# A change to a kernel

A Trainium2 kernel in raw Bass. Each change is traced through the code before it is run; then its result is given, and at the end why.

## The inputs

From the reference program:

~~~python
D_MODEL = 1024
BATCH = 1
SEQ = 256
DEPTH = 1
D_MIX = D_MODEL
MOBA_HEADS = 8
MOBA_HEAD_DIM = 64
MOBA_WIDTH = MOBA_HEADS * MOBA_HEAD_DIM
MOBA_BLOCK = 256
MOBA_TOPK = 3
MOBA_QCHUNK = 128
ROPE_THETA = 500000.0
ROPE_DIM = MOBA_HEAD_DIM // 4
DN_HEADS = 4
DN_KEY_DIM = 128
DN_VAL_DIM = 128
DN_QK_WIDTH = DN_HEADS * DN_KEY_DIM
DN_WIDTH = DN_HEADS * DN_VAL_DIM
DN_CONV = 4
DN_CONV_CH = 2 * DN_QK_WIDTH + DN_WIDTH
DN_CHUNK = 64
IN_SPLITS = (MOBA_WIDTH, MOBA_WIDTH, MOBA_WIDTH, MOBA_WIDTH,
             DN_QK_WIDTH, DN_QK_WIDTH, DN_WIDTH, DN_WIDTH, DN_HEADS, DN_HEADS)
D_IN = sum(IN_SPLITS)
NORM_EPS = 1e-6
NEG_INF = -1e30
kernel_name = "hymba_moba_gated_deltanet_layer"
_drawn_inputs = setup_inputs
def setup_inputs(seed: int = 0) -> dict:
    key = jax.random.key(seed)
    ks = jax.random.split(key, 12)
    f32 = jnp.float32
    nrm = lambda k_, shape: jax.random.normal(k_, shape, f32)
    x = nrm(ks[0], (BATCH, SEQ, D_MODEL))
    c = nrm(ks[1], (BATCH, D_MODEL))
    ada_w = nrm(ks[2], (DEPTH, D_MODEL, 3 * D_MODEL)) * (0.5 * D_MODEL ** -0.5)
    ada_b = 0.01 * nrm(ks[3], (DEPTH, 3 * D_MODEL))
    pre_norm_w = 1.0 + 0.02 * nrm(ks[4], (DEPTH, D_MODEL))
    post_norm_w = 1.0 + 0.02 * nrm(ks[5], (DEPTH, D_MODEL))
    w_in = nrm(ks[6], (DEPTH, D_MODEL, D_IN)) * D_MODEL ** -0.5
    conv_w = nrm(ks[7], (DEPTH, DN_CONV, DN_CONV_CH)) * DN_CONV ** -0.5
    a_log = jnp.log(jax.random.uniform(ks[8], (DEPTH, DN_HEADS), f32, 1.0, 16.0))
    dt = jnp.exp(jax.random.uniform(ks[9], (DEPTH, DN_HEADS), f32, math.log(0.001), math.log(0.1)))
    dt_bias = dt + jnp.log(-jnp.expm1(-dt))
    dn_norm_w = 1.0 + 0.02 * nrm(ks[10], (DEPTH, DN_VAL_DIM))
    w_out = nrm(ks[11], (DEPTH, D_MIX, D_MODEL)) * D_MIX ** -0.5
    return {"x": x, "c": c, "ada_w": ada_w, "ada_b": ada_b, "pre_norm_w": pre_norm_w,
            "post_norm_w": post_norm_w, "w_in": w_in, "conv_w": conv_w, "a_log": a_log,
            "dt_bias": dt_bias, "dn_norm_w": dn_norm_w, "w_out": w_out}
def setup_inputs(seed=0):
    import zlib
    import numpy as np
    out = dict(_drawn_inputs(seed))
    spreads = {}
    factors = {'ada_b': 4.716, 'pre_norm_w': 6.122, 'post_norm_w': 22.603, 'dn_norm_w': 27.97}
    for name, (base, spread) in spreads.items():
        noise = np.random.default_rng([zlib.crc32(name.encode()), seed]).standard_normal(out[name].shape)
        drawn = base * np.exp(spread * noise) if base else spread * noise
        out[name] = __import__('jax').numpy.asarray(drawn.astype(out[name].dtype))
    for name, factor in factors.items():
        out[name] = (out[name] * factor).astype(out[name].dtype)
    return out
~~~

## The kernel

This version passes the check below. Parts that the changes do not touch are left out, as marked.

~~~python
from contextlib import ExitStack
import numpy as np
import concourse.bass as bass
from concourse import mybir
F32 = mybir.dt.float32
F32R = mybir.dt.float32r
ACT = mybir.ActivationFunctionType
ALU = mybir.AluOpType
AX = mybir.AxisListType
P = 128
D = 1024
S = 256
NT = S // P
NK = D // P
AH, AD = 8, 64
AW = AH * AD
DH, DK = 4, 128
DW = DH * DK
CHUNK = 64
NCH = S // CHUNK
EPS = 1e-6
NTH = NT * DH
MQ, MK, MV, MG = 0, AW, 2 * AW, 3 * AW
DQ, DZ, DBA = 4 * AW, 4 * AW + 3 * DW, 4 * AW + 4 * DW
NQKV = 3 * DW // P
R_C, R_SHIFT, R_SCALE, R_PRE, R_DNW, R_CONV = 0, 8, 16, 24, 32, 33
NROWS = R_CONV + 4 * NQKV
LEVELS = 6
HALF = P // 2
C_ID, C_COS, C_SIN, C_TRI, C_CHK, C_MA, C_MQ, C_CM, C_LV = 0, 128, 384, 640, 768, 896, 1024, 1152, 1408
NCONST = C_LV + LEVELS * HALF
UNIT = 1024
RAW = 5
SPL = 4
N1 = 2 * NK
N2 = 20
N3 = NK
HQ = 3 * DW // 2
GROUPS = [MQ, MK, MG, MV, MQ + 256, MK + 256, MV + 256, MG + 256, DZ, DZ + 256]
def build(nc, x, c, ada_w, ada_b, pre_w, post_w, w_in, conv_w, a_log, dt_bias, dnw, w_out, const, out):
    with ExitStack() as ctx:
        def sb(name, shape, dt=F32, into=ctx):
            return into.enter_context(nc.sbuf_tensor(name, shape, dt))
        def sem(name):
            return ctx.enter_context(nc.semaphore(name))
        bank = [ctx.enter_context(nc.psum_tensor(f"bank{b}", [P, 512], F32)) for b in range(8)]
        cst = sb("cst", [P, NCONST])
        ident = cst[:, C_ID:C_ID + P]
        pcol = sb("pcol", [P, NROWS])
        convh = sb("convh", [P, 4 * NQKV])
        dnwh = sb("dnwh", [P, 1])
        ones = sb("ones", [P, P])
        epsc = sb("epsc", [P, 2])
        sml = sb("sml", [P, 64])
        dab = sb("dab", [P, 8])
        mod_a = sb("mod_a", [P, NK])
        mod_b = sb("mod_b", [P, NK])
# ... lines 58 to 68 left out
        hhi = sb("hhi", [P, NK, S], F32R)
        hlo = sb("hlo", [P, NK, S], F32R)
        raw = sb("raw", [P, RAW, UNIT])
# ... lines 72 to 83 left out
            ada0 = sb("ada0", [P, NK, 512], into=e)
# ... lines 85 to 89 left out
            qkvs = sb("qkvs", [P, NQKV, S], into=e)
            acc = sb("acc", [P, 2, 512], into=e)
# ... lines 92 to 95 left out
        rot = sb("rot", [P, 3, 512])
        pr, pT = sb("pr", [P, 2, 384]), sb("pT", [P, 2, 384])
        with ExitStack() as e:
            xs = sb("xs", [P, NT, D], into=e)
            xn = sb("xn", [P, NT, D], into=e)
            ada1 = sb("ada1", [P, NK, 512], into=e)
            sb("hold_hT", [P, NK, S], into=e)
            cv = sb("cv", [P, NQKV, S], into=e)
        def th_array(name):
            return sb(name, [P, NTH, P])
# ... lines 106 to 112 left out
        on = sb("on", [P, DH, P])
        ada = [ada0, ada1]
# ... lines 115 to 118 left out
        x_loaded = [sem(f"x_loaded{t}") for t in range(NT)]
        ada_loaded = [[sem(f"ada_loaded{s}{h}") for h in range(NK)] for s in range(2)]
        raw_loaded = [sem(f"raw_loaded{s}") for s in range(RAW)]
        dve_step, act_step = sem("dve_step"), sem("act_step")
        pool_init, tt_init, dve_init, prow_turned, pcol_done, c_tanh, sc_done, xms_done, xstd_done, xrstd_done, xn_done, xT_ready, expa_done = map(
            sem, ("pool_init", "tt_init", "dve_init", "prow_turned", "pcol_done", "c_tanh", "sc_done", "xms_done", "xstd_done",
                  "xrstd_done", "xn_done", "xT_ready",
                  "expa_done"))
        acc_done, mod_ready, mod_read, h_done, hhi_done, hlo_done = map(
            sem, ("acc_done", "mod_ready", "mod_read", "h_done", "hhi_done", "hlo_done"))
        hi_done, lo_done, dve_lo_done, unit_done, group_ready = map(sem, ("hi_done", "lo_done", "dve_lo_done", "unit_done", "group_ready"))
        qkv_ready, tap_done, conv_done, ctanh_done, silu_done, sq_done = map(
            sem, ("qkv_ready", "tap_done", "conv_done", "ctanh_done", "silu_done", "sq_done"))
# ... lines 132 to 147 left out
                  "oa_split"))
        gate_acc, gate_ready, gp_done, y_ready, ysq_done, ysum_done, ygate_done, ystd_done, y_done = map(
            sem, ("gate_acc", "gate_ready", "gp_done", "y_ready", "ysq_done", "ysum_done", "ygate_done", "ystd_done", "y_done"))
        def raw_u(n):
            return raw[:, n % RAW, 0:(HQ if n < N1 else UNIT)]
        def split_u(buf, n):
            return buf[:, n % SPL, 0:(HQ if n < N1 else UNIT)]
        def four(b):
            return bank[b][:, :].rearrange("p (h j) -> p h j", h=4)
        def two(b):
            return bank[b][:, :].rearrange("p (a s) -> p a s", a=2)
        def heads(a, t):
            return a[:, t * DH:(t + 1) * DH, :]
        def odd(ap, l):
            return ap.rearrange("p (n two b) -> p n two b", two=2, b=1 << l)[:, :, 1, :]
        def heads_odd(a, t, l):
            return heads(a, t).rearrange("p h (n two b) -> p (h n) two b", two=2, b=1 << l)[:, :, 1, :]
        def halves(b, o):
            return bank[b][:, o:o + DH * HALF].rearrange("p (h j) -> p h j", h=DH)
        def over_cols(ap):
            return ap.unsqueeze(2).to_broadcast([P, DH, P])
        BULK, ATT, YB = [7, 0], [1, 6], [[7, 0], [1, 6]]
        GQK = {0: (qT, 0), 1: (kT, 0), 4: (qT, 2), 5: (kT, 2)}
        GV = {3: 0, 6: 1}
        GG = {2: (gm, 0), 7: (gm, 2), 8: (gz, 0), 9: (gz, 2)}
        ROPES, VS, GATES = sorted(GQK), sorted(GV), sorted(GG)
        QKV_ORDER = [4, 5, 6, 7, 0, 1, 2, 3, 8, 9, 10, 11]
        PAIRS = QKV_ORDER[::2]
        DVE_LO = (13, 15, 16, 19, 22, 25, 28, 31, 34, 37, 40, 43)
        def bank_of_group(u):
            return BULK[u % 2]
        def low_part(n):
            if n in DVE_LO:
                return dve_lo_done, sum(u <= n for u in DVE_LO)
            return lo_done, n + 1 - sum(u <= n for u in DVE_LO)
        def used_up(n):
            if n < N1 - 2:
                return unit_done, n + 1
            if n < N1:
                return qkv_ready, len(PAIRS)
            j = n - N1
            if j < N2:
                return (unit_done, N1 - 2 + j // 2 + 1) if j % 2 == 0 else (group_ready, j // 2 + 1)
            return unit_done, N1 - 2 + N2 // 2 + j - N2 + 1
        block = ctx.enter_context(nc.Block())
        @block.sync
        def _(sp):
            for r0, n, src in ((R_C, 8, c.rearrange("a (r p) -> (a r) p", p=P)),
# ... lines 196 to 198 left out
                               (R_CONV, 4 * NQKV, conv_w.rearrange("a j (i p) -> (a j i) p", p=P))):
                sp.dma_start(prow[r0:r0 + n, :], src).then_inc(prow_loaded, 16)
            sp.dma_start(ident, const[:, C_ID:C_ID + P]).then_inc(ident_loaded, 16)
            def load_ada(q):
                if q >= 2:
                    sp.wait_ge(acc_done, q - 1)
                for k in range(NK):
                    src = ada_w[0, k * P:(k + 1) * P, 0:2 * D].rearrange("p (a n) -> p a n", a=2)[:, :, q * 256:(q + 1) * 256]
                    sp.dma_start(ada[q % 2][:, k, :].rearrange("p (a n) -> p a n", a=2), src).then_inc(ada_loaded[q % 2][k], 16)
            def load_unit(n):
                if n >= RAW:
                    sp.wait_ge(*low_part(n - RAW))
                if n < N1:
                    k, hf = n // 2, n % 2
                    src, dst = w_in[0, k * P:(k + 1) * P, DQ + hf * HQ:DQ + (hf + 1) * HQ], raw_u(n)
                elif n < N1 + N2:
                    u, hf = (n - N1) // 2, (n - N1) % 2
                    src = w_in[0, hf * 4 * P:(hf + 1) * 4 * P, GROUPS[u]:GROUPS[u] + 256].rearrange("(k p) n -> p k n", p=P)
                    dst = raw_u(n).rearrange("p (k n) -> p k n", k=4)
                else:
                    k = n - N1 - N2
                    src, dst = w_out[0, k * P:(k + 1) * P, :], raw_u(n)
                sp.dma_start(dst, src).then_inc(raw_loaded[n % RAW], 16)
            def load_gate(i):
                if i == 0:
                    sp.wait_ge(acc_done, 3)
                else:
                    sp.wait_ge(gate_acc, NK)
                for hf in range(2):
                    src = ada_w[0, 4 * hf * P:(4 * hf + 4) * P, 2 * D + i * 512:2 * D + (i + 1) * 512]
                    sp.dma_start(ada0[:, 4 * hf:4 * hf + 4, :],
                                 src.rearrange("(k p) n -> p k n", p=P)).then_inc(ada_loaded[0][4 * hf], 16)
            def load_constants():
                sp.dma_start(cst[:, C_COS:], const[:, C_COS:]).then_inc(const_loaded, 16)
            def load_gates():
                sp.dma_start(dab[:, 0:4], dt_bias[0].partition_broadcast(P)).then_inc(dab_loaded, 16)
                sp.dma_start(dab[:, 4:8], a_log[0].partition_broadcast(P)).then_inc(dab_loaded, 16)
                sp.dma_start(wba[:, :, :], w_in[0, :, DBA:DBA + 8].rearrange("(k p) n -> p k n", p=P)).then_inc(wba_loaded, 16)
            def load_gate_bias():
                sp.wait_ge(pool_init, 1)
                sp.dma_start(accg[0:1, :], ada_b[:, 2 * D:3 * D]).then_inc(gbias_loaded, 16)
            def load_last():
                sp.wait_ge(gate_acc, 2 * NK)
                sp.dma_start(outb[:, 0, :], post_w[0].partition_broadcast(P)).then_inc(postw_loaded, 16)
                sp.dma_start(xres[:, :, :], x[0].rearrange("(t p) n -> p t n", p=P)).then_inc(xres_loaded, 16)
            load_ada(0)
            load_gate_bias()
            load_unit(0)
            load_unit(1)
            load_ada(1)
            load_unit(2)
            load_unit(3)
            load_unit(4)
            load_ada(2)
            load_unit(5)
            load_unit(6)
            load_unit(7)
            load_unit(8)
            load_ada(3)
            load_unit(9)
            load_unit(10)
            load_gates()
# ... lines 261 to 306 left out
            def lo(n):
                pool.wait_ge(hi_done, n + 1)
                pool.tensor_tensor(split_u(wlo, n), raw_u(n), split_u(whi, n).bitcast(F32), ALU.subtract).then_inc(lo_done, 1)
            def start_inverse():
                pool.wait_ge(hlo_done, 4)
                pool.tensor_copy(tt[:, :, :], ident.unsqueeze(1).to_broadcast([P, NTH, P])).then_inc(tt_init, 1)
            def rope_sin(r):
                pool.wait_ge(const_loaded, 16)
                pool.wait_ge(shuffled, r + 1)
                if r >= 1:
                    pool.wait_ge(rope_done, r)
                pool.tensor_tensor(rot[:, 1, :].rearrange("p (a s) -> p a s", a=2), rot[:, 0, :].rearrange("p (a s) -> p a s", a=2),
                                   cst[:, C_SIN:C_SIN + S].unsqueeze(1).to_broadcast([P, 2, S]), ALU.mult).then_inc(times_sin, 1)
# ... lines 320 to 357 left out
        def _(act):
            steps = [0]
            def link(ins):
                steps[0] += 1
                ins.then_inc(act_step, 1)
                act.wait_ge(act_step, steps[0])
            def hi(n):
                act.wait_ge(raw_loaded[n % RAW], 16 * (n // RAW + 1))
                if n >= SPL:
                    act.wait_ge(*used_up(n - SPL))
                act.activation(split_u(whi, n), raw_u(n), ACT.Copy).then_inc(hi_done, 1)
            for t in range(NT):
                act.dma_start(xs[:, t, :], x[0, t * P:(t + 1) * P, :]).then_inc(x_loaded[t], 16)
            act.wait_ge(pcol_done, 1)
            act.activation(sml[:, 0:8], pcol[:, R_C:R_C + 8], ACT.Tanh, scale=0.5).then_inc(c_tanh, 1)
            for t in range(NT):
                act.wait_ge(x_loaded[t], 16)
                act.activation(xn[:, t, :], xs[:, t, :], ACT.Square, accum_out=sml[:, 16 + t:17 + t]).then_inc(xms_done, 1)
            act.wait_ge(xms_done, 2)
            act.wait_ge(dve_init, 1)
            act.activation(sml[:, 18:20], sml[:, 16:18], ACT.Sqrt, scale=1.0 / D, bias=epsc[:, 0:1]).then_inc(xstd_done, 1)
            act.wait_ge(xrstd_done, 1)
            for t in range(NT):
                act.activation(xn[:, t, :], xs[:, t, :], ACT.Copy, scale=sml[:, 20 + t:21 + t]).then_inc(xn_done, 1)
            def h_hi(q):
                act.wait_ge(h_done, q + 1)
                act.activation(hhi[:, 2 * q:2 * q + 2, :], two(7), ACT.Copy).then_inc(hhi_done, 1)
            def ba_hi():
                act.wait_ge(wba_loaded, 16)
                act.activation(wbs[:, :, 0:8], wba[:, :, :], ACT.Copy).then_inc(wba_hi, 1)
            def baT_copy():
                act.wait_ge(baT_ready, 1)
                act.activation(baT[:, :], bank[6][0:16, 0:S], ACT.Copy).then_inc(baT_copied, 1)
            def taps(m):
                act.wait_ge(qkv_ready, m + 1)
                for i in (PAIRS[m], PAIRS[m] + 1):
                    act.activation(cv[:, i, :], bank[i // 2][:, (i % 2) * S:(i % 2 + 1) * S], ACT.Copy,
                                   scale=convh[:, 3 * NQKV + i:3 * NQKV + i + 1]).then_inc(tap_done, 1)
            def conv_tanh(m):
                i = PAIRS[m]
                act.wait_ge(conv_done, m + 1)
                if m >= 2:
                    act.wait_ge(silu_done, m - 1)
                act.activation(th[:, m % 2, :].rearrange("p (a s) -> p a s", a=2), cv[:, i:i + 2, :], ACT.Tanh).then_inc(ctanh_done, 1)
            def squares(j):
                act.wait_ge((ktok_ready, qtok_ready)[j // 2], j % 2 + 1)
                act.activation(sq[:, j, :], bank[(2, 3, 6, 1)[j]][:, :], ACT.Square).then_inc(sq_done, 1)
            def softplus():
                act.wait_ge(ba_abs, 1)
                link(act.activation(zz[:, 2:4, :], zz[:, 4:6, :], ACT.Exp, scale=-1.0))
                act.activation(zz[:, 4:6, :], zz[:, 2:4, :], ACT.Ln, bias=1.0).then_inc(ba_ln, 1)
                act.wait_ge(dab_loaded, 32)
                act.activation(dab[:, 4:8], dab[:, 4:8], ACT.Exp).then_inc(expa_done, 1)
            def norms():
                act.wait_ge(sq_summed, 4)
                act.activation(lsq[:, 0, :], ssq[:, 0, :], ACT.Ln, bias=epsc[:, 0:1]).then_inc(lsq_done, 1)
                act.activation(lsq[:, 1, :], ssq[:, 1, :], ACT.Ln, bias=epsc[:, 1:2], scale=float(DK)).then_inc(lsq_done, 1)
            def factors():
                act.wait_ge(cols_done, 1)
                act.activation(ecol[:, :, :], cols[:, 0:3, :], ACT.Exp).then_inc(ecol_done, 1)
                act.activation(glx[:, :], gcs[:, 2 * NTH:], ACT.Exp).then_inc(ecol_done, 1)
            def decays(t):
                act.wait_ge(rows_ready, t + 1)
                act.activation(heads(qd, t), four(5), ACT.Exp).then_inc(rows_exp, 1)
                for a in range(2):
                    act.wait_ge(row_sums, 2 * t + a + 1)
                    act.activation(heads(dec[:, a, :, :], t), heads(dec[:, a, :, :], t), ACT.Exp).then_inc(dec_done, 1)
            def ti_copy(l, t):
                act.wait_ge(turned, NT * (l - 1) + t + 1)
                act.activation(heads(ti, t), four(3 + 2 * t), ACT.Copy).then_inc(ti_done, 1)
            def v_copy(i):
                u = VS[i]
                act.wait_ge(group_ready, u + 1)
                act.activation(vt[:, :, i * 256:(i + 1) * 256], two(bank_of_group(u)), ACT.Copy).then_inc(v_copied, 1)
# ... lines 432 to 447 left out
            def pT_copy(m):
                act.wait_ge(pT_ready, m + 1)
                if m >= 1:
                    act.wait_ge(pv_ready, m)
                for e in range(2):
                    act.activation(pT[:, e, :], bank[ATT[e]][:, 0:384], ACT.Copy).then_inc(pT_copied, 1)
# ... lines 454 to 460 left out
            def wT_copy(t):
                act.wait_ge(wT_ready, t + 1)
                act.activation(heads(wT, t), four(2 + 2 * t), ACT.Copy, scale=-1.0).then_inc(wT_copied, 1)
            def vnew_copy(n):
                act.wait_ge(vnew_ready, n + 1)
                r = slice((n % 2) * CHUNK, (n % 2 + 1) * CHUNK)
                act.activation(heads(vnew, n // 2)[r], four(2)[r], ACT.Copy).then_inc(vnew_copied, 1)
# ... lines 468 to 474 left out
            def dn_hi(t):
                act.wait_ge(odn_done, t + 1)
                act.activation(ohi[:, 4:8, t * P:(t + 1) * P], stg[:, t, :].rearrange("p (h s) -> p h s", h=4), ACT.Copy).then_inc(odn_hi, 1)
            def y_norm(t):
                act.wait_ge(oss_done, 2)
                for hf in range(2):
                    act.wait_ge(y_ready, 1 if t == 0 else 2 + hf)
                    if t >= 1 and hf == 0:
                        act.wait_ge(ysq_done, 2 * t)
                    act.activation(th[:, hf, :], bank[YB[t][hf]][:, :], ACT.Square,
                                   accum_out=sml[:, 40 + 2 * t + hf:41 + 2 * t + hf]).then_inc(ysq_done, 1)
                act.wait_ge(ysum_done, t + 1)
                act.activation(sml[:, 46 + t:47 + t], sml[:, 44 + t:45 + t], ACT.Sqrt, scale=1.0 / D, bias=epsc[:, 0:1]).then_inc(ystd_done, 1)
            hi(0)
            hi(1)
            h_hi(0)
            hi(2)
            hi(3)
            hi(4)
            hi(5)
            h_hi(1)
            hi(6)
            hi(7)
            hi(8)
            hi(9)
            h_hi(2)
            hi(10)
            hi(11)
            hi(12)
            h_hi(3)
            hi(13)
            ba_hi()
            hi(14)
# ... lines 508 to 599 left out
        def _(dve):
            steps = [0]
            def link(ins):
                steps[0] += 1
                ins.then_inc(dve_step, 1)
                dve.wait_ge(dve_step, steps[0])
            dve.memset(ones[:, :], 1.0)
            dve.memset(epsc[:, 0:1], EPS)
            dve.memset(epsc[:, 1:2], DK * EPS).then_inc(dve_init, 1)
            dve.wait_ge(prow_turned, 1)
            dve.tensor_copy(pcol[:, :], bank[7][:, 0:NROWS]).then_inc(pcol_done, 1)
            dve.wait_ge(pcol_done, 1)
            dve.tensor_scalar(convh[:, :], pcol[:, R_CONV:], 0.5, None, ALU.mult)
            dve.tensor_scalar(dnwh[:, :], pcol[:, R_DNW:R_DNW + 1], 0.5, None, ALU.mult)
            dve.wait_ge(c_tanh, 1)
            link(dve.scalar_tensor_tensor(sml[:, 8:16], sml[:, 0:8], 1.0, pcol[:, R_C:R_C + 8], ALU.add, ALU.mult))
            dve.tensor_scalar(sml[:, 24:32], sml[:, 8:16], 0.5, None, ALU.mult).then_inc(sc_done, 1)
            dve.wait_ge(sc_done, 1)
            def h_lo(q):
                dve.wait_ge(hhi_done, q + 1)
                k2 = slice(2 * q, 2 * q + 2)
                dve.tensor_tensor(hlo[:, k2, :], two(7), hhi[:, k2, :].bitcast(F32), ALU.subtract).then_inc(hlo_done, 1)
            def ba_lo():
                dve.wait_ge(wba_hi, 1)
                dve.tensor_tensor(wbs[:, :, 8:16], wba[:, :, :], wbs[:, :, 0:8].bitcast(F32), ALU.subtract).then_inc(wba_split, 1)
            def lo(n):
                dve.wait_ge(hi_done, n + 1)
                dve.tensor_tensor(split_u(wlo, n), raw_u(n), split_u(whi, n).bitcast(F32), ALU.subtract).then_inc(dve_lo_done, 1)
            def x_rstd():
                dve.wait_ge(xstd_done, 1)
                dve.reciprocal(sml[:, 20:22], sml[:, 18:20]).then_inc(xrstd_done, 1)
            def mod_sums(q, k0, k1):
                a = bank[6][:, :]
                for k in range(k0, k1):
                    w, c_k = ada[q % 2][:, k, :], sml[:, 24 + k:25 + k]
                    dve.wait_ge(ada_loaded[q % 2][k], 16 * (q // 2 + 1))
                    if k == 0:
                        link(dve.tensor_scalar(a, w, c_k, None, ALU.mult))
                    elif k < NK - 1:
                        link(dve.scalar_tensor_tensor(a, w, c_k, a, ALU.mult, ALU.add))
                    else:
                        dve.scalar_tensor_tensor(acc[:, q % 2, :], w, c_k, a, ALU.mult, ALU.add).then_inc(acc_done, 1)
            def modulate(q):
                k2, b = slice(2 * q, 2 * q + 2), bank[6]
                dve.wait_ge(mod_ready, q + 1)
                dve.tensor_tensor(mod_b[:, k2], b[:, 0:2], pcol[:, R_SHIFT + 2 * q:R_SHIFT + 2 * q + 2], ALU.add)
                link(dve.tensor_tensor(sml[:, 32:34], b[:, 2:4], pcol[:, R_SCALE + 2 * q:R_SCALE + 2 * q + 2], ALU.add))
                dve.scalar_tensor_tensor(mod_a[:, k2], sml[:, 32:34], 1.0, pcol[:, R_PRE + 2 * q:R_PRE + 2 * q + 2],
                                         ALU.add, ALU.mult).then_inc(mod_read, 1)
                dve.wait_ge(mod_read, q + 1)
                dve.wait_ge(xT_ready, q + 1)
                for i in range(2):
                    k, h = 2 * q + i, bank[7][:, i * S:(i + 1) * S]
                    ins = dve.tensor_scalar(h, h, mod_a[:, k:k + 1], mod_b[:, k:k + 1], ALU.mult, ALU.add)
                ins.then_inc(h_done, 1)
            def conv(m):
                for i in (PAIRS[m], PAIRS[m] + 1):
                    b = bank[i // 2][:, (i % 2) * S:(i % 2 + 1) * S]
                    dve.wait_ge(tap_done, 2 * m + 2)
                    for j in range(1, 4):
                        w = convh[:, (3 - j) * NQKV + i:(3 - j) * NQKV + i + 1]
                        ins = dve.scalar_tensor_tensor(cv[:, i, j:], b[:, 0:S - j], w, cv[:, i, j:], ALU.mult, ALU.add)
                        if j < 3 or i == PAIRS[m]:
                            link(ins)
                ins.then_inc(conv_done, 1)
            def conv_silu(m):
                i = PAIRS[m]
                dve.wait_ge(ctanh_done, m + 1)
                dve.scalar_tensor_tensor(qkvs[:, i:i + 2, :], th[:, m % 2, :].rearrange("p (a s) -> p a s", a=2), 1.0, cv[:, i:i + 2, :],
                                         ALU.add, ALU.mult).then_inc(silu_done, 1)
# ... lines 670 to 687 left out
            def cum_copy():
                dve.wait_ge(cum_ready, 1)
                dve.tensor_copy(gcs[:, :], bank[6][:, 0:4 * NTH]).then_inc(cum_copied, 1)
            def sum_squares(j):
                dve.wait_ge(sq_done, j + 1)
                dve.tensor_reduce(ssq[:, j // 2, (j % 2) * DH:(j % 2 + 1) * DH], sq[:, j, :].rearrange("p (h n) -> p h n", h=DH), AX.X,
                                  ALU.add).then_inc(sq_summed, 1)
# ... lines 695 to 704 left out
            def k_tokens(t):
                dve.wait_ge(ktok_ready, t + 1)
                dve.wait_ge(ecol_done, 2)
                dve.tensor_tensor(heads(kw, t), four(2 + t), over_cols(ecol[:, 0, t * DH:(t + 1) * DH]), ALU.mult)
                dve.tensor_tensor(heads(kd, t), four(2 + t), over_cols(ecol[:, 1, t * DH:(t + 1) * DH]), ALU.mult).then_inc(ktok_used, 1)
            def v_tokens(t):
                dve.wait_ge(vtok_ready, t + 1)
                dve.tensor_tensor(heads(vb, t), four(4 + t), over_cols(ecol[:, 2, t * DH:(t + 1) * DH]), ALU.mult).then_inc(vtok_used, 1)
# ... lines 713 to 742 left out
            def merge(l, t):
                dve.wait_ge(x_ready, NT * (l - 1) + t + 1)
                x_t = halves(2 + 2 * t, DH * HALF).rearrange("p h (n b) -> p (h n) b", b=1 << l)
                dve.tensor_tensor(heads_odd(tt, t, l), heads_odd(tt, t, l), x_t, ALU.subtract).then_inc(t_done, 1)
# ... lines 747 to 760 left out
            def gate(i):
                u = GATES[i]
                dst, j = GG[u]
                dve.wait_ge(gtanh_done, i + 1)
                dve.scalar_tensor_tensor(dst[:, j:j + 2, :], th[:, i % 2, :].rearrange("p (a s) -> p a s", a=2), 1.0, two(bank_of_group(u)),
                                         ALU.add, ALU.mult).then_inc(gate_done, 1)
# ... lines 767 to 784 left out
            def gated_heads(m):
                dve.wait_ge(pv_ready, m + 1)
                dve.wait_ge(gate_done, 1 if m < 2 else 2)
                if m >= 2:
                    dve.wait_ge(oa_split, m - 1)
                dve.scalar_tensor_tensor(stg[:, m % 2, 0:S], bank[1][:, 0:S], 0.5, gm[:, m, :], ALU.mult, ALU.mult).then_inc(oa_done, 1)
            def heads_lo(m):
                dve.wait_ge(oa_hi, m + 1)
                dve.tensor_tensor(olo[:, m, :], stg[:, m % 2, 0:S], ohi[:, m, :].bitcast(F32), ALU.subtract).then_inc(oa_split, 1)
# ... lines 794 to 803 left out
            def gate_rows(i):
                dve.wait_ge(gate_ready, i + 1)
                dve.wait_ge(postw_loaded, 16)
                dve.tensor_tensor(accg[:, i * 512:(i + 1) * 512], bank[6][:, :], outb[:, 0, i * 512:(i + 1) * 512], ALU.mult).then_inc(gp_done, 1)
# ... lines 808 to 818 left out
            def o_sums(t):
                dve.wait_ge(osq_done, t + 1)
                dve.tensor_reduce(stat[:, 48 + 4 * t:52 + 4 * t], th[:, t, :].rearrange("p (h j) -> p h j", h=4), AX.X, ALU.add).then_inc(oss_done, 1)
            def o_scale(t):
                dve.wait_ge(ostd_done, t + 1)
                link(dve.reciprocal(stat[:, 64 + 4 * t:68 + 4 * t], stat[:, 56 + 4 * t:60 + 4 * t]))
                if t >= 1:
                    dve.wait_ge(oT_ready, t)
                dve.tensor_tensor(on[:, :, :], four(4 + t), over_cols(stat[:, 64 + 4 * t:68 + 4 * t]), ALU.mult).then_inc(on_done, 1)
            def o_gate(t):
                dve.wait_ge(oT_ready, t + 1)
                dve.wait_ge(oa_split, 4)
                dve.scalar_tensor_tensor(stg[:, t, :].rearrange("p (h s) -> p h s", h=4), four(4 + t), dnwh[:, :], gz[:, :, t * P:(t + 1) * P],
                                         ALU.mult, ALU.mult).then_inc(odn_done, 1)
            def dn_lo(t):
                dve.wait_ge(odn_hi, t + 1)
                dve.tensor_tensor(olo[:, 4:8, t * P:(t + 1) * P], stg[:, t, :].rearrange("p (h s) -> p h s", h=4),
                                  ohi[:, 4:8, t * P:(t + 1) * P].bitcast(F32), ALU.subtract).then_inc(odn_split, 1)
            def finish(t):
                dve.wait_ge(ysq_done, 2 * t + 2)
                dve.tensor_tensor(sml[:, 44 + t:45 + t], sml[:, 40 + 2 * t:41 + 2 * t], sml[:, 41 + 2 * t:42 + 2 * t], ALU.add).then_inc(ysum_done, 1)
                dve.wait_ge(gp_done, 2)
                dve.wait_ge(xres_loaded, 16)
# ... lines 842 to 847 left out
                for hf in range(2):
                    dve.scalar_tensor_tensor(o[hf], o[hf], sml[:, 48 + t:49 + t], xres[:, t, hf * 512:(hf + 1) * 512],
                                             ALU.mult, ALU.add).then_inc(y_done, 1)
            mod_sums(0, 0, 4)
            x_rstd()
            mod_sums(0, 4, 8)
            modulate(0)
            h_lo(0)
            mod_sums(1, 0, 8)
            modulate(1)
            h_lo(1)
            mod_sums(2, 0, 8)
            modulate(2)
            h_lo(2)
            mod_sums(3, 0, 8)
            modulate(3)
            h_lo(3)
            lo(13)
            lo(15)
            ba_lo()
            lo(16)
            conv(0)
            conv(1)
# ... lines 871 to 971 left out
        def _(pe):
            def three(out, a, b, ia, ib, start, stop, skip=False):
                pe.matmul(out, a[0][ia], b[0][ib], start=start, stop=False, skip_group_check=skip)
                pe.matmul(out, a[1][ia], b[0][ib], start=False, stop=False, skip_group_check=skip)
                return pe.matmul(out, a[0][ia], b[1][ib], start=False, stop=stop, skip_group_check=skip)
            w_parts, h_parts, o_parts = (whi, wlo), (hhi, hlo), (ohi, olo)
            pe.wait_ge(prow_loaded, 16 * 5)
            pe.wait_ge(ident_loaded, 16)
            pe.transpose(bank[7][:, 0:NROWS], prow[0:NROWS, :], ident[0:NROWS, 0:NROWS]).then_inc(prow_turned, 1)
            def x_turn(q):
                if q == 0:
                    pe.wait_ge(pcol_done, 1)
                    pe.wait_ge(xn_done, NT)
                else:
                    pe.wait_ge(hlo_done, q)
                for i in range(2):
                    for t in range(NT):
                        k = 2 * q + i
                        ins = pe.transpose(bank[7][:, i * S + t * P:i * S + (t + 1) * P], xn[:, t, k * P:(k + 1) * P], ident)
                ins.then_inc(xT_ready, 1)
            def mod(q):
                pe.wait_ge(acc_done, q + 1)
                for i in range(4):
                    ins = pe.matmul(bank[6][:, i:i + 1], acc[:, q % 2, i * P:(i + 1) * P], ones[:, 0:1], start=True, stop=True)
                ins.then_inc(mod_ready, 1)
            def qkv_unit_tile(k, i):
                n, o = 2 * k + i // 6, (i % 6) * P
                return three(bank[i // 2][:, (i % 2) * S:(i % 2 + 1) * S], w_parts, h_parts,
                             (slice(None), n % SPL, slice(o, o + P)), (slice(None), k, slice(None)),
                             start=(k == 0 and i % 2 == 0), stop=(k == NK - 1), skip=True)
            def qkv_products(n):
                k = n // 2
                pe.wait_ge(hlo_done, k // 2 + 1)
                pe.wait_ge(*low_part(n))
                for i in range(6 * (n % 2), 6 * (n % 2) + 6):
                    ins = qkv_unit_tile(k, i)
                ins.then_inc(unit_done, 1)
            def last_qkv_products():
                k = NK - 1
                pe.wait_ge(*low_part(2 * k))
                pe.wait_ge(*low_part(2 * k + 1))
                for m, i in enumerate(PAIRS):
                    qkv_unit_tile(k, i)
                    qkv_unit_tile(k, i + 1).then_inc(qkv_ready, 1)
# ... lines 1016 to 1023 left out
            def ba_turn():
                pe.wait_ge(baT_copied, 1)
                for t in range(NT):
                    ins = pe.transpose(bank[6][:, S + 16 * t:S + 16 * t + 16], baT[:, t * P:(t + 1) * P], ident[0:16, 0:16])
                ins.then_inc(ba_ready, 1)
# ... lines 1029 to 1070 left out
            def q_turn(t):
                pe.wait_ge(silu_done, 4)
                pe.wait_ge(cum_copied, 1)
                for h in range(DH):
                    ins = pe.transpose(four((6, 1)[t])[:, h, :], qkvs[:, h, t * P:(t + 1) * P], ident)
                ins.then_inc(qtok_ready, 1)
            def k_turn(t):
                pe.wait_ge(silu_done, 2)
                for h in range(DH):
                    ins = pe.transpose(four(2 + t)[:, h, :], qkvs[:, 4 + h, t * P:(t + 1) * P], ident)
                ins.then_inc(ktok_ready, 1)
            def v_turn(t):
                pe.wait_ge(silu_done, 6)
                pe.wait_ge(row_sums, 4)
                for h in range(DH):
                    ins = pe.transpose(four(4 + t)[:, h, :], qkvs[:, 8 + h, t * P:(t + 1) * P], ident)
                ins.then_inc(vtok_ready, 1)
# ... lines 1088 to 1137 left out
            def w_products(t):
                pe.wait_ge(t_done, NT * (LEVELS - 1) + t + 1)
                for h in range(DH):
                    i = t * DH + h
                    ins = pe.matmul(four(2 + 2 * t)[:, h, :], kw[:, i, :], tt[:, i, :], start=True, stop=True)
                ins.then_inc(wT_ready, 1)
# ... lines 1144 to 1191 left out
            def o_turn(t):
                pe.wait_ge(on_done, t + 1)
                for h in range(DH):
                    ins = pe.transpose(four(4 + t)[:, h, :], on[:, h, :], ident)
                ins.then_inc(oT_ready, 1)
# ... lines 1197 to 1212 left out
            def p_turn(m):
                pe.wait_ge(pn_done, m + 1)
                for e in range(2):
                    for i in range(3):
                        ins = pe.transpose(bank[ATT[e]][:, i * P:(i + 1) * P], pr[:, e, i * P:(i + 1) * P], ident)
                ins.then_inc(pT_ready, 1)
# ... lines 1219 to 1259 left out
                    ins.then_inc(y_ready, 1)
                elif t == NT - 1:
                    ins.then_inc(unit_done, 1)
            x_turn(0)
            mod(0)
            x_turn(1)
            qkv_products(0)
            qkv_products(1)
            mod(1)
            qkv_products(2)
            qkv_products(3)
            x_turn(2)
            qkv_products(4)
            qkv_products(5)
            mod(2)
            qkv_products(6)
            qkv_products(7)
            x_turn(3)
            qkv_products(8)
            qkv_products(9)
            mod(3)
            qkv_products(10)
            qkv_products(11)
            qkv_products(12)
# ... lines 1284 to 1423 left out
_INS = ["x", "c", "ada_w", "ada_b", "pre_norm_w", "post_norm_w", "w_in", "conv_w", "a_log", "dt_bias", "dn_norm_w", "w_out"]
def kernel(**inputs):
# ... lines 1426 to 1429 left out
    for name in _INS + ["consts"]:
        a = constants() if name == "consts" else np.ascontiguousarray(inputs[name])
        arrays[f"in_{name}"] = a
        aps[name] = nc.dram_tensor(f"in_{name}", a.shape, mybir.dt.from_np(a.dtype), kind="ExternalInput").ap()
    out = nc.dram_tensor("out_y", (1, S, D), F32, kind="ExternalOutput").ap()
# ... lines 1435 to 1439 left out
~~~

## The check

Each version is built for the chip and then run in the instruction-level simulator with its race detector on. The run must end, and the outputs must be finite and agree with the reference within bounds. A version can fail by a data race, a semaphore race, a deadlock, NaN or inf, wrong values, a read of memory that it has not written, or a refusal by the build. The simulator fills memory that was never written with NaN and refuses most reads of bytes that still belong to an earlier tile.

## Change 1, to the kernel above

~~~diff
--- before.py
+++ after.py
@@ -49,6 +49,7 @@
         pcol = sb("pcol", [P, NROWS])
         convh = sb("convh", [P, 4 * NQKV])
         dnwh = sb("dnwh", [P, 1])
+        scale1 = sb("scale1", [P, NK])
         ones = sb("ones", [P, P])
         epsc = sb("epsc", [P, 2])
         sml = sb("sml", [P, 64])
@@ -97,9 +98,10 @@
         pr, pT = sb("pr", [P, 2, 384]), sb("pT", [P, 2, 384])
         with ExitStack() as e:
             xs = sb("xs", [P, NT, D], into=e)
+            xT = xs[:, :, :].rearrange("p t (k s) -> p (t k) s", s=S)
             xn = sb("xn", [P, NT, D], into=e)
             ada1 = sb("ada1", [P, NK, 512], into=e)
-            sb("hold_hT", [P, NK, S], into=e)
+            early = sb("early", [P, 2, UNIT], into=e)
             cv = sb("cv", [P, NQKV, S], into=e)
         def th_array(name):
             return sb(name, [P, NTH, P])
@@ -119,13 +121,14 @@
         x_loaded = [sem(f"x_loaded{t}") for t in range(NT)]
         ada_loaded = [[sem(f"ada_loaded{s}{h}") for h in range(NK)] for s in range(2)]
         raw_loaded = [sem(f"raw_loaded{s}") for s in range(RAW)]
+        early_loaded = [sem(f"early_loaded{n}") for n in range(RAW, N1)]
         dve_step, act_step = sem("dve_step"), sem("act_step")
-        pool_init, tt_init, dve_init, prow_turned, pcol_done, c_tanh, sc_done, xms_done, xstd_done, xrstd_done, xn_done, xT_ready, expa_done = map(
+        pool_init, tt_init, dve_init, prow_turned, pcol_done, c_tanh, sc_done, xms_done, xstd_done, xrstd_done, xn_done, xT_ready, xT_done, expa_done = map(
             sem, ("pool_init", "tt_init", "dve_init", "prow_turned", "pcol_done", "c_tanh", "sc_done", "xms_done", "xstd_done",
                   "xrstd_done", "xn_done", "xT_ready",
-                  "expa_done"))
-        acc_done, mod_ready, mod_read, h_done, hhi_done, hlo_done = map(
-            sem, ("acc_done", "mod_ready", "mod_read", "h_done", "hhi_done", "hlo_done"))
+                  "xT_done", "expa_done"))
+        acc_done, mod_ready, mod_sum, mod_read, h_done, hhi_done, hlo_done = map(
+            sem, ("acc_done", "mod_ready", "mod_sum", "mod_read", "h_done", "hhi_done", "hlo_done"))
         hi_done, lo_done, dve_lo_done, unit_done, group_ready = map(sem, ("hi_done", "lo_done", "dve_lo_done", "unit_done", "group_ready"))
         qkv_ready, tap_done, conv_done, ctanh_done, silu_done, sq_done = map(
             sem, ("qkv_ready", "tap_done", "conv_done", "ctanh_done", "silu_done", "sq_done"))
@@ -148,8 +151,23 @@
                   "oa_split"))
         gate_acc, gate_ready, gp_done, y_ready, ysq_done, ysum_done, ygate_done, ystd_done, y_done = map(
             sem, ("gate_acc", "gate_ready", "gp_done", "y_ready", "ysq_done", "ysum_done", "ygate_done", "ystd_done", "y_done"))
+        qkvs_flat = qkvs[:, :, :].rearrange("p i s -> p (i s)")
+        cv_flat = cv[:, :, :].rearrange("p i s -> p (i s)")
+        rot_flat = rot[:, :, :].rearrange("p i s -> p (i s)")
+        homes = ([early[:, i, 0:HQ] for i in range(2)] + [qkvs_flat[:, i * HQ:(i + 1) * HQ] for i in range(4)] +
+                 [rot_flat[:, 0:HQ]] + [cv_flat[:, i * HQ:(i + 1) * HQ] for i in range(4)])
         def raw_u(n):
-            return raw[:, n % RAW, 0:(HQ if n < N1 else UNIT)]
+            if n < RAW:
+                return raw[:, n, 0:HQ]
+            if n < N1:
+                return homes[n - RAW]
+            return raw[:, (n - N1) % RAW, :]
+        def loaded(n):
+            if n < RAW:
+                return raw_loaded[n], 16
+            if n < N1:
+                return early_loaded[n - RAW], 16
+            return raw_loaded[(n - N1) % RAW], 16 * ((n - N1) // RAW + 2)
         def split_u(buf, n):
             return buf[:, n % SPL, 0:(HQ if n < N1 else UNIT)]
         def four(b):
@@ -173,6 +191,9 @@
         ROPES, VS, GATES = sorted(GQK), sorted(GV), sorted(GG)
         QKV_ORDER = [4, 5, 6, 7, 0, 1, 2, 3, 8, 9, 10, 11]
         PAIRS = QKV_ORDER[::2]
+        DVE_K = (6, 8, 8, 8)
+        def mod_bank(q):
+            return 7 if q == 0 else 6 + q % 2
         DVE_LO = (13, 15, 16, 19, 22, 25, 28, 31, 34, 37, 40, 43)
         def bank_of_group(u):
             return BULK[u % 2]
@@ -201,12 +222,14 @@
             sp.dma_start(ident, const[:, C_ID:C_ID + P]).then_inc(ident_loaded, 16)
             def load_ada(q):
                 if q >= 2:
-                    sp.wait_ge(acc_done, q - 1)
+                    sp.wait_ge(mod_ready, q - 1)
                 for k in range(NK):
                     src = ada_w[0, k * P:(k + 1) * P, 0:2 * D].rearrange("p (a n) -> p a n", a=2)[:, :, q * 256:(q + 1) * 256]
                     sp.dma_start(ada[q % 2][:, k, :].rearrange("p (a n) -> p a n", a=2), src).then_inc(ada_loaded[q % 2][k], 16)
             def load_unit(n):
-                if n >= RAW:
+                if N1 <= n < N1 + RAW:
+                    sp.wait_ge(*low_part(n - N1))
+                elif n >= N1 + RAW:
                     sp.wait_ge(*low_part(n - RAW))
                 if n < N1:
                     k, hf = n // 2, n % 2
@@ -218,7 +241,7 @@
                 else:
                     k = n - N1 - N2
                     src, dst = w_out[0, k * P:(k + 1) * P, :], raw_u(n)
-                sp.dma_start(dst, src).then_inc(raw_loaded[n % RAW], 16)
+                sp.dma_start(dst, src).then_inc(loaded(n)[0], 16)
             def load_gate(i):
                 if i == 0:
                     sp.wait_ge(acc_done, 3)
@@ -253,8 +276,8 @@
             load_unit(5)
             load_unit(6)
             load_unit(7)
+            load_ada(3)
             load_unit(8)
-            load_ada(3)
             load_unit(9)
             load_unit(10)
             load_gates()
@@ -362,26 +385,35 @@
                 ins.then_inc(act_step, 1)
                 act.wait_ge(act_step, steps[0])
             def hi(n):
-                act.wait_ge(raw_loaded[n % RAW], 16 * (n // RAW + 1))
+                act.wait_ge(*loaded(n))
                 if n >= SPL:
                     act.wait_ge(*used_up(n - SPL))
                 act.activation(split_u(whi, n), raw_u(n), ACT.Copy).then_inc(hi_done, 1)
             for t in range(NT):
                 act.dma_start(xs[:, t, :], x[0, t * P:(t + 1) * P, :]).then_inc(x_loaded[t], 16)
-            act.wait_ge(pcol_done, 1)
-            act.activation(sml[:, 0:8], pcol[:, R_C:R_C + 8], ACT.Tanh, scale=0.5).then_inc(c_tanh, 1)
             for t in range(NT):
                 act.wait_ge(x_loaded[t], 16)
                 act.activation(xn[:, t, :], xs[:, t, :], ACT.Square, accum_out=sml[:, 16 + t:17 + t]).then_inc(xms_done, 1)
+            act.wait_ge(pcol_done, 1)
+            act.activation(sml[:, 0:8], pcol[:, R_C:R_C + 8], ACT.Tanh, scale=0.5).then_inc(c_tanh, 1)
             act.wait_ge(xms_done, 2)
             act.wait_ge(dve_init, 1)
             act.activation(sml[:, 18:20], sml[:, 16:18], ACT.Sqrt, scale=1.0 / D, bias=epsc[:, 0:1]).then_inc(xstd_done, 1)
             act.wait_ge(xrstd_done, 1)
             for t in range(NT):
                 act.activation(xn[:, t, :], xs[:, t, :], ACT.Copy, scale=sml[:, 20 + t:21 + t]).then_inc(xn_done, 1)
+            def xT_copy(b):
+                act.wait_ge(xT_ready, b + 1)
+                act.activation(xT[:, 2 * b:2 * b + 2, :], two(b), ACT.Copy).then_inc(xT_done, 1)
+            def modulated(q):
+                act.wait_ge(mod_read, q + 1)
+                act.wait_ge(xT_done, q + 1)
+                for k in (2 * q, 2 * q + 1):
+                    act.activation(two(6 + q % 2)[:, k % 2, :], xT[:, k, :], ACT.Identity, scale=mod_a[:, k:k + 1],
+                                   bias=mod_b[:, k:k + 1]).then_inc(h_done, 1)
             def h_hi(q):
-                act.wait_ge(h_done, q + 1)
-                act.activation(hhi[:, 2 * q:2 * q + 2, :], two(7), ACT.Copy).then_inc(hhi_done, 1)
+                act.wait_ge(h_done, 2 * q + 2)
+                act.activation(hhi[:, 2 * q:2 * q + 2, :], two(6 + q % 2), ACT.Copy).then_inc(hhi_done, 1)
             def ba_hi():
                 act.wait_ge(wba_loaded, 16)
                 act.activation(wbs[:, :, 0:8], wba[:, :, :], ACT.Copy).then_inc(wba_hi, 1)
@@ -485,23 +517,31 @@
                                    accum_out=sml[:, 40 + 2 * t + hf:41 + 2 * t + hf]).then_inc(ysq_done, 1)
                 act.wait_ge(ysum_done, t + 1)
                 act.activation(sml[:, 46 + t:47 + t], sml[:, 44 + t:45 + t], ACT.Sqrt, scale=1.0 / D, bias=epsc[:, 0:1]).then_inc(ystd_done, 1)
+            xT_copy(0)
             hi(0)
+            modulated(0)
+            h_hi(0)
+            xT_copy(1)
+            xT_copy(2)
+            xT_copy(3)
             hi(1)
-            h_hi(0)
             hi(2)
+            modulated(1)
+            h_hi(1)
             hi(3)
             hi(4)
+            modulated(2)
+            h_hi(2)
             hi(5)
-            h_hi(1)
             hi(6)
             hi(7)
+            modulated(3)
+            h_hi(3)
             hi(8)
             hi(9)
-            h_hi(2)
             hi(10)
             hi(11)
             hi(12)
-            h_hi(3)
             hi(13)
             ba_hi()
             hi(14)
@@ -611,6 +651,7 @@
             dve.wait_ge(pcol_done, 1)
             dve.tensor_scalar(convh[:, :], pcol[:, R_CONV:], 0.5, None, ALU.mult)
             dve.tensor_scalar(dnwh[:, :], pcol[:, R_DNW:R_DNW + 1], 0.5, None, ALU.mult)
+            dve.tensor_scalar(scale1[:, :], pcol[:, R_SCALE:R_SCALE + 8], 1.0, None, ALU.add)
             dve.wait_ge(c_tanh, 1)
             link(dve.scalar_tensor_tensor(sml[:, 8:16], sml[:, 0:8], 1.0, pcol[:, R_C:R_C + 8], ALU.add, ALU.mult))
             dve.tensor_scalar(sml[:, 24:32], sml[:, 8:16], 0.5, None, ALU.mult).then_inc(sc_done, 1)
@@ -618,7 +659,7 @@
             def h_lo(q):
                 dve.wait_ge(hhi_done, q + 1)
                 k2 = slice(2 * q, 2 * q + 2)
-                dve.tensor_tensor(hlo[:, k2, :], two(7), hhi[:, k2, :].bitcast(F32), ALU.subtract).then_inc(hlo_done, 1)
+                dve.tensor_tensor(hlo[:, k2, :], two(6 + q % 2), hhi[:, k2, :].bitcast(F32), ALU.subtract).then_inc(hlo_done, 1)
             def ba_lo():
                 dve.wait_ge(wba_hi, 1)
                 dve.tensor_tensor(wbs[:, :, 8:16], wba[:, :, :], wbs[:, :, 0:8].bitcast(F32), ALU.subtract).then_inc(wba_split, 1)
@@ -629,29 +670,27 @@
                 dve.wait_ge(xstd_done, 1)
                 dve.reciprocal(sml[:, 20:22], sml[:, 18:20]).then_inc(xrstd_done, 1)
             def mod_sums(q, k0, k1):
-                a = bank[6][:, :]
+                a = bank[6 + q % 2][:, :]
+                if q == 1 and k0 == 0:
+                    dve.wait_ge(mod_read, 1)
+                if q >= 2 and k0 == 0:
+                    dve.wait_ge(hlo_done, q - 1)
                 for k in range(k0, k1):
                     w, c_k = ada[q % 2][:, k, :], sml[:, 24 + k:25 + k]
                     dve.wait_ge(ada_loaded[q % 2][k], 16 * (q // 2 + 1))
                     if k == 0:
                         link(dve.tensor_scalar(a, w, c_k, None, ALU.mult))
-                    elif k < NK - 1:
+                    elif k < DVE_K[q] - 1:
                         link(dve.scalar_tensor_tensor(a, w, c_k, a, ALU.mult, ALU.add))
                     else:
                         dve.scalar_tensor_tensor(acc[:, q % 2, :], w, c_k, a, ALU.mult, ALU.add).then_inc(acc_done, 1)
             def modulate(q):
-                k2, b = slice(2 * q, 2 * q + 2), bank[6]
+                k2, b = slice(2 * q, 2 * q + 2), bank[mod_bank(q)]
                 dve.wait_ge(mod_ready, q + 1)
+                dve.tensor_tensor(b[:, 4:6], b[:, 2:4], scale1[:, k2], ALU.add).then_inc(mod_sum, 1)
                 dve.tensor_tensor(mod_b[:, k2], b[:, 0:2], pcol[:, R_SHIFT + 2 * q:R_SHIFT + 2 * q + 2], ALU.add)
-                link(dve.tensor_tensor(sml[:, 32:34], b[:, 2:4], pcol[:, R_SCALE + 2 * q:R_SCALE + 2 * q + 2], ALU.add))
-                dve.scalar_tensor_tensor(mod_a[:, k2], sml[:, 32:34], 1.0, pcol[:, R_PRE + 2 * q:R_PRE + 2 * q + 2],
-                                         ALU.add, ALU.mult).then_inc(mod_read, 1)
-                dve.wait_ge(mod_read, q + 1)
-                dve.wait_ge(xT_ready, q + 1)
-                for i in range(2):
-                    k, h = 2 * q + i, bank[7][:, i * S:(i + 1) * S]
-                    ins = dve.tensor_scalar(h, h, mod_a[:, k:k + 1], mod_b[:, k:k + 1], ALU.mult, ALU.add)
-                ins.then_inc(h_done, 1)
+                dve.wait_ge(mod_sum, q + 1)
+                dve.tensor_tensor(mod_a[:, k2], b[:, 4:6], pcol[:, R_PRE + 2 * q:R_PRE + 2 * q + 2], ALU.mult).then_inc(mod_read, 1)
             def conv(m):
                 for i in (PAIRS[m], PAIRS[m] + 1):
                     b = bank[i // 2][:, (i % 2) * S:(i % 2 + 1) * S]
@@ -848,18 +887,23 @@
                 for hf in range(2):
                     dve.scalar_tensor_tensor(o[hf], o[hf], sml[:, 48 + t:49 + t], xres[:, t, hf * 512:(hf + 1) * 512],
                                              ALU.mult, ALU.add).then_inc(y_done, 1)
-            mod_sums(0, 0, 4)
+            mod_sums(0, 0, 2)
             x_rstd()
-            mod_sums(0, 4, 8)
+            mod_sums(0, 2, 6)
             modulate(0)
+            mod_sums(1, 0, 2)
             h_lo(0)
-            mod_sums(1, 0, 8)
+            mod_sums(1, 2, 8)
+            mod_sums(2, 0, 2)
             modulate(1)
+            mod_sums(2, 2, 4)
             h_lo(1)
-            mod_sums(2, 0, 8)
+            mod_sums(2, 4, 8)
+            mod_sums(3, 0, 2)
             modulate(2)
+            mod_sums(3, 2, 4)
             h_lo(2)
-            mod_sums(3, 0, 8)
+            mod_sums(3, 4, 8)
             modulate(3)
             h_lo(3)
             lo(13)
@@ -978,21 +1022,23 @@
             pe.wait_ge(prow_loaded, 16 * 5)
             pe.wait_ge(ident_loaded, 16)
             pe.transpose(bank[7][:, 0:NROWS], prow[0:NROWS, :], ident[0:NROWS, 0:NROWS]).then_inc(prow_turned, 1)
-            def x_turn(q):
-                if q == 0:
-                    pe.wait_ge(pcol_done, 1)
-                    pe.wait_ge(xn_done, NT)
-                else:
-                    pe.wait_ge(hlo_done, q)
-                for i in range(2):
+            def x_turn(b):
+                pe.wait_ge(xn_done, NT)
+                for k in (2 * b, 2 * b + 1):
                     for t in range(NT):
-                        k = 2 * q + i
-                        ins = pe.transpose(bank[7][:, i * S + t * P:i * S + (t + 1) * P], xn[:, t, k * P:(k + 1) * P], ident)
+                        ins = pe.transpose(bank[b][:, (k % 2) * S + t * P:(k % 2) * S + (t + 1) * P], xn[:, t, k * P:(k + 1) * P], ident)
                 ins.then_inc(xT_ready, 1)
+            def mod_direct(k):
+                pe.wait_ge(sc_done, 1)
+                pe.wait_ge(ada_loaded[0][k], 16)
+                for i in range(4):
+                    pe.matmul(bank[7][:, i:i + 1], ada[0][:, k, i * P:(i + 1) * P], sml[:, 24 + k:25 + k], start=(k == DVE_K[0] and i == 0),
+                              stop=False, skip_group_check=True)
             def mod(q):
                 pe.wait_ge(acc_done, q + 1)
                 for i in range(4):
-                    ins = pe.matmul(bank[6][:, i:i + 1], acc[:, q % 2, i * P:(i + 1) * P], ones[:, 0:1], start=True, stop=True)
+                    ins = pe.matmul(bank[mod_bank(q)][:, i:i + 1], acc[:, q % 2, i * P:(i + 1) * P], ones[:, 0:1],
+                                    start=(q > 0), stop=True, skip_group_check=(q == 0))
                 ins.then_inc(mod_ready, 1)
             def qkv_unit_tile(k, i):
                 n, o = 2 * k + i // 6, (i % 6) * P
@@ -1002,6 +1048,8 @@
             def qkv_products(n):
                 k = n // 2
                 pe.wait_ge(hlo_done, k // 2 + 1)
+                if k == 0:
+                    pe.wait_ge(xT_done, 3 if n == 0 else 4)
                 pe.wait_ge(*low_part(n))
                 for i in range(6 * (n % 2), 6 * (n % 2) + 6):
                     ins = qkv_unit_tile(k, i)
@@ -1260,24 +1308,26 @@
                     ins.then_inc(y_ready, 1)
                 elif t == NT - 1:
                     ins.then_inc(unit_done, 1)
+            mod_direct(6)
             x_turn(0)
+            mod_direct(7)
             mod(0)
             x_turn(1)
+            x_turn(2)
+            x_turn(3)
             qkv_products(0)
             qkv_products(1)
             mod(1)
             qkv_products(2)
             qkv_products(3)
-            x_turn(2)
             qkv_products(4)
+            mod(2)
             qkv_products(5)
-            mod(2)
             qkv_products(6)
             qkv_products(7)
-            x_turn(3)
+            mod(3)
             qkv_products(8)
             qkv_products(9)
-            mod(3)
             qkv_products(10)
             qkv_products(11)
             qkv_products(12)
~~~

### Trace

1. The hunks in order:
 - `scale1` is added, 8 floats per partition.
 - `xT` is a view of `xs`; `early` replaces `hold_hT`, 2048 floats for 2048.
 - New semaphores: eleven `early_loaded`, `xT_done`, `mod_sum`.
 - `homes`, `raw_u` and `loaded` move units 5 to 15 into `early`, `qkvs`, `rot`, `cv`.
 - `DVE_K` and `mod_bank` are added.
 - `load_ada` waits on `mod_ready`; `load_unit` waits only from n=16; `load_ada(3)` moves before unit 8.
 - ACT: tanh after the squares; `xT_copy`, `modulated`; `h_done` counts two per q; new order.
 - DVE: `scale1` write, alternating banks 6/7, split sums, shorter `modulate`.
 - PE: `x_turn` into banks 0 to 3, `mod_direct`, `mod` into `mod_bank(q)`, an `xT_done` wait, new order.

2. Views. HQ is 768. `qkvs` and `cv` hold 12*256=3072=4*768 each; `rot` holds 1536, of which 768 is used. 2+4+1+4=11=N1-RAW, so unit 5 is `homes[0]` and unit 15 is `homes[10]`. `xT` is 2*4=8 blocks of 256. All in bounds.

3. Can a home be overwritten while its unit is unread? `cv` is first written by `taps(0)` after `qkv_ready` 1. `last_qkv_products` has by then waited for `low_part(14)`=(lo_done, 14) and `low_part(15)`=(dve_lo_done, 2), covering Pool's units 12 and 14 and DVE's 13 and 15. Each `lo` waits `hi_done`, so the `hi` reads are over too. `conv_silu` writes `qkvs` later still, and `rot` belongs to the ropes after the groups. Those close.

4. Does another tenant of `early` write first? The printed early writer into the `th_array` space is `start_inverse`, after `hlo_done` 4. ACT runs `hi(5)` and `hi(6)` before `modulated(3)`, so those reads precede. Pool's place for `lo(5)`, `lo(6)` relative to it, and where `tt` lies, are left out. No printed line shows a conflict. `xT` is last read by `modulated(3)`, which precedes `hlo_done` 4.

5. Do slot counts hold in `raw`? Units 0 to 4 give 16 on slots 0 to 4. Unit 16 goes to slot 0, waits `low_part(0)`, and `loaded(16)` asks 32. Unit 21 waits `low_part(16)` and asks 48. Unit 43 is slot 27%5=2, asking 16*(5+2)=112: the early unit plus 18,23,28,33,38,43 is seven DMAs. One load is in flight per slot, in line with the Trainium skill's DMA page, which advises one semaphore per in-flight slot.

6. Is `ada` reused safely? `load_ada(2)` waits `mod_ready` 1. `mod(0)` follows `mod_direct(6)` and `(7)` on PE and waits `acc_done` 1, so all eight rows of `ada0` are read. `load_ada(3)` waits `mod_ready` 2, behind `acc_done` 2. `load_gate(0)` waits `acc_done` 3, when DVE has read all eight rows with `DVE_K[2]`=8.

7. Accumulation for q=0. DVE takes k=0..5; at k=5, `k < DVE_K[q] - 1` fails and `acc` is written. PE takes k=6 and 7. `start` is true only at k=6, i=0. By the Trainium skill's PSUM page this clears the written bits of the whole bank, so columns 1 to 3 overwrite on first touch, k=7 adds, and `mod(0)` with `start=False` adds the rest. Bank 7 held the turned `prow`; `sc_done` follows `pcol_done`, so that read is finished. `x_turn(0)` between them targets bank 0. The sum is complete.

8. `modulate(0)`: bank 7 columns 2:4 plus `scale1` go to 4:6, then `mod_sum` 1 is awaited before 4:6 times the pre weight. That equals (b+scale+1)*pre. Each instruction has one PSUM input and fp32 output. `scale1` is written on DVE ahead of the linked instruction. `mod_b` precedes the `mod_read` increment in DVE's FIFO.

9. Bank 6/7 collisions?
 - q=0: sums in 6, mod in 7, `modulated(0)` writes 6 after `mod_read` 1, while `mod_sums(1,0,2)` waits `mod_read` 1 and uses 7.
 - `mod(1)` writes 7 after `acc_done` 2. `mod_sums(2,0,2)` waits `hlo_done` 1 and takes 6, which `h_hi(0)` and `h_lo(0)` have left.
 - `modulated(1)` writes 7 after `mod_read` 2, beside DVE in 6. `mod_sums(3,0,2)` waits `hlo_done` 2 and takes 7; `mod(2)` writes 6 after `acc_done` 3.
 - `modulated(2)` is in 6, DVE in 7; `mod(3)` writes 7 after `acc_done` 4.
 Every pair is in different banks or ordered. `acc` slot 0 is rewritten after `mod_ready` 1, slot 1 after `mod_ready` 2.

10. Banks 0 to 3: `x_turn(b)` fills bank b and `xT_copy(b)` reads it. `qkv_products(0)` writes banks 0,1,2 and waits `xT_done` 3; `qkv_products(1)` writes 3,4,5 and waits 4. `xT_copy` overwrites `xs` only after `xT_ready`, hence after `xn_done` 2, when the last reads of `xs` are over. Dropping the old `pcol_done` wait is harmless since bank 7 is no longer its target.

11. Is there a cycle? Start: tanh needs `pcol_done`; `sc_done` needs tanh; PE waits `sc_done`. `x_rstd` comes after two sums, and ACT's sqrt depends only on `xms_done` and `dve_init`. ACT: `xT_copy(0)`, `hi(0)`, `modulated(0)` need `mod(0)`, reached after `x_turn(0)` and `acc_done` 1. `hi(1)` follows `xT_copy(3)`, whose turns precede `qkv_products(0)`.

12. Middle: `modulate(1)` needs `mod(1)`, behind units 0 and 1, both split. Before it `mod_sums(2,0,2)` needs `load_ada(2)`, released at `mod_ready` 1. `modulated(2)` needs `mod(2)`, behind `qkv_products(4)`; `hi(4)` is earlier on ACT and needs `unit_done` 1. The sums of q=3 need `load_ada(3)`, released at `mod_ready` 2.

13. Last: `modulated(3)` needs `mod(3)`, behind products 5 to 7; `hi(5)`, `hi(6)`, `hi(7)` precede it and need `unit_done` 2, 3, 4. `qkv_products(12)` wants `hlo_done` 4, after `h_lo(3)`. `h_done` reaches 2, 4, 6, 8 against `2*q+2`. No cycle.

14. `modulated` uses Identity with per-partition scale and bias, the affine form that the Trainium skill's ScalarE page gives. It reads `xT` blocks after `xT_done` q+1, and writes fp32 to PSUM, legal for ScalarE.

15. Weighing. No printed line leaves an access unordered, a count wrong or a wait unmet. The riskiest new access is the early landing of units in `cv`, closed by the two `low_part` waits in `last_qkv_products`; unseen aliases of `qkvs` and `early` are the remaining doubt. The forecast is a pass.

Verdict before the run: it passes the check (chance of passing: 83 in 100).

### Result

The version passed the check.

## Why change 1 passed

A near version failed with a data race:

~~~text
RaceCondition: Single-core race (core 0)
WRITE(ada0) without proper synchronization with prior op READ(ada0) which is PE instruction #2, but this WRITE is only synchronized with PE instructions through #1. The current op is SDMA packets on HWDGE queue of SP (qSPDynamicHW) engines 0,1,2,3,4,5,6,7,8,9,10,11,12,13,14,15 (#33 on engine 0).
Prior Instruction I-1261 :  PE Matmult wait:S[ada_loaded06]>=16 out=[dt.float32@bank7_set:[[512, 128], [1, 1]]] in=[dt.float32@sml_set+30:[[64, 128], [1, 1]], dt.float32@ada0_set+3072:[[4096, 128], [1, 128]]] start_tensor_calc=True stop_tensor_calc=False tile_size=(128, 128) tile_position=(0, 0) 
[cut]
~~~

From that version to this one (the hunks that bear on the fault; 6 others are left out):

~~~diff
--- before.py
+++ after.py
@@ -223,5 +223,5 @@
             def load_ada(q):
                 if q >= 2:
-                    sp.wait_ge(acc_done, q - 1)
+                    sp.wait_ge(mod_ready, q - 1)
                 for k in range(NK):
                     src = ada_w[0, k * P:(k + 1) * P, 0:2 * D].rearrange("p (a n) -> p a n", a=2)[:, :, q * 256:(q + 1) * 256]
~~~

The easiest place to break is the reuse of `ada0`. With `DVE_K[0]` = 6, DVE reads rows 0 to 5 for q=0 and then raises `acc_done`. Rows 6 and 7 are read by PE in `mod_direct`, so `acc_done` 1 says nothing about them.

The passing version has `load_ada` wait with `sp.wait_ge(mod_ready, q - 1)`. For q=2 that is `mod_ready` 1, raised by the last matmul of `mod(0)`. That matmul follows both `mod_direct` calls on PE and itself waits for `acc_done` 1. The skill's TensorE page says that matmuls complete in program order, so one wait covers the readers on both engines.

The near version waited with `sp.wait_ge(acc_done, q - 1)`. Its message names a write to `ada0` against a PE Matmult that waits on `ada_loaded06`, reads `ada0_set+3072` (6*512, row 6) and `sml_set+30` (24+6), and writes bank 7 with `start_tensor_calc=True`. That is `mod_direct(6)`, i=0. The write is likely the row 6 DMA of `load_ada(2)`; the message does not name the row. "Only synchronized with PE instructions through #1" fits: the DVE chain behind `acc_done` reaches only the `prow` transpose.

The deciding rule, that a DMA must be ordered after every reader of the bytes it overwrites, comes from the message; the missing order comes from the code.

The trace in hindsight. The forecast was right. Step 6 decided it: it ties `mod_ready` 1 to both `mod_direct` calls and to `acc_done` 1, which is the order the near version lacked.

Step 11 is false in "ACT's sqrt depends only on `xms_done` and `dve_init`". On ACT the sqrt also stands behind `act.wait_ge(pcol_done, 1)` and the tanh. No cycle follows, since `pcol_done` needs only the `prow` turn and its loads.

Step 15 called the `cv` landing the riskiest access, while the failure actually seen nearby was in `ada0`. Step 4 rested on left-out lines for the place of `tt` and for Pool's reads of the early units. The pass settles those aliases for the simulator only; the chip was not run.

To carry over. When part of a buffer's reads moves to another engine, check that the wait guarding its next DMA covers the last read on every engine, and not only the counter of the engine that used to read it all.
